# A change to a kernel

A Trainium2 kernel in raw Bass. Each change is traced through the code before it is run; then its result is given, and at the end why.

## The inputs

From the reference program:

~~~python
D_MODEL = 1024
BATCH = 1
SEQ = 512
DEPTH = 1
D_MIX = D_MODEL
D_A = D_MIX // 2
D_B = D_MIX - D_A
HEAD_DIM = 64
N_GROUPS_A = D_A // HEAD_DIM
N_GROUPS_B = D_B // HEAD_DIM
K_SHORT = 3
K_CONFORMER = 31
K_FFN = 3
D_FF = 2816
D_IN = 3 * D_A + 2 * D_B
RMS_EPS = 1e-6
LN_EPS = 1e-5
DEPTH_2 = 2
CHUNK = 64
N_MIXERS = 2
RET_HEADS = 4
RET_DK = D_MODEL // RET_HEADS
RET_DV = 2 * RET_DK
RET_QK = RET_HEADS * RET_DK
RET_VW = RET_HEADS * RET_DV
ROPE_BASE = 10000.0
ATT_HEADS = 16
ATT_DH = D_MODEL // ATT_HEADS
PAST_CHUNKS = 8
BAND_PAST = PAST_CHUNKS * CHUNK
BAND = (PAST_CHUNKS + 1) * CHUNK
MAX_REL = 256
REL_TABLE = MAX_REL + CHUNK
D_FF_2 = 4 * D_MODEL
EPS = 1e-6
_drawn_inputs = setup_inputs
def setup_inputs(seed=0):
    out = dict(first_inputs(seed))
    for name, value in second_inputs(seed + 1).items():
        if name != "x":
            out[name + "_2"] = value
    return out
def setup_inputs(seed=0):
    import zlib
    import numpy as np
    out = dict(_drawn_inputs(seed))
    spreads = {}
    factors = {'ln_b_b': 4.739,
     'ret_gn_g_2': 13.802,
     'att_rel_bias_2': 64.0,
     'mlp_norm_g_2': 4.615,
     'att_w_in_2': 3.485,
     'att_w_out_2': 3.43}
    for name, (base, spread) in spreads.items():
        noise = np.random.default_rng([zlib.crc32(name.encode()), seed]).standard_normal(out[name].shape)
        drawn = base * np.exp(spread * noise) if base else spread * noise
        out[name] = __import__('jax').numpy.asarray(drawn.astype(out[name].dtype))
    for name, factor in factors.items():
        out[name] = (out[name] * factor).astype(out[name].dtype)
    return out
~~~

## The kernel

This version passes the check below. Parts that the changes do not touch are left out, as marked.

~~~python
from contextlib import ExitStack
import concourse.bass as bass
from concourse import mybir
import numpy as np
F32 = mybir.dt.float32
F32R = mybir.dt.float32r
ALU = mybir.AluOpType
ACT = mybir.ActivationFunctionType
P = 128
SEQ = 512
D = 1024
KT = D // P
ST = SEQ // P
# ... lines 14 to 16 left out
TAPS = 31
PADC = TAPS // 2
UPW = SEQ + 2 * PADC
RET_HEADS = 4
ATT_HEADS = 16
MLP_CHUNKS = 4
# ... lines 23 to 40 left out
FIRST_TAP = [0, 0, TENSOR_TAPS + POOL_TAPS, TENSOR_TAPS + POOL_TAPS]
# ... lines 42 to 52 left out
OUT_PIECES = ((0, 0, D), (1, 0, D), (2, 0, D), (3, 0, D // 2), (3, D // 2, D))
OUT_BY_ACT = 3
# ... lines 55 to 58 left out
PACKED = 1280
TURNED = ((4, 0, 512), (5, 512, 512), (6, 1024, 256))
SCORES = {0: (2, 0), 2: (2, 128), 3: (3, 0), 1: (6, 256)}
# ... lines 62 to 70 stand in the diff
IN_A = ("b11", "t2", "t3", "t4")
LAST_TILES = [4, 6, 5, 7, 0, 2, 1, 3]
def begins_of(phases, f):
    return sum(len(BLOCK_KINDS[g]) for g in phases[:phases.index(f)])
# ... lines 75 to 84 left out
class Counts:
    def __init__(self, engine, sems):
        self.engine = engine
# ... lines 88 to 90 left out
    def made(self, sem, k=1):
        self.of[sem].n += k
        self.latest = sem
        return k
    def next(self, sem, k=1):
        self.of[sem].n += k
        return self.of[sem].value()
    def now(self, sem):
        return self.of[sem].value()
    def own(self):
        return self.latest, self.of[self.latest].value()
def build(nc, phases, x_in, w_in, w_out, w_gate, w_up, w_down, ret_w_in, ret_w_out, att_w_in,
# ... lines 103 to 106 left out
    with ctx:
# ... lines 108 to 113 left out
        hh, hl = hid[:, 0, :, :], hid[:, 1, :, :]
# ... lines 115 to 128 left out
        kh, kl = k_parts[:, 0:2, :], k_parts[:, 2:4, :]
# ... lines 130 to 133 left out
        ssq = sb("sum_of_squares", [P, SEQ])
        diag_rows = sb("diagonals", [P, SEQ])
# ... lines 136 to 146 left out
        ps = ctx.enter_context(nc.psum_tensor("ps", [P, 8, SEQ], F32))
# ... lines 148 to 151 left out
        ms, root, rc, t4 = (cols[:, 4 * k:4 * k + 4] for k in range(4))
        ms2, r1c = cols[:, 16:20], cols[:, 20:24]
        mv = cols[:, 24:32].rearrange("p (i c) -> p i c", c=2)
# ... lines 155 to 173 left out
        cos, sin, decay = part(0, SEQ), part(512, SEQ), part(1024, 2, SEQ)
        sg, o_sb, ptf = part(2048, 4, SEQ), part(4096, ST, SEQ), part(6144, PACKED)
        holders = [raw[:, 0, :], raw[:, 1, :], holder_0[:, :], part(7424, 2048)]
        sum_slots = [hid[:, :, 0:2, :], hid[:, :, 2:4, :], third_sum[:, :, :, :]]
        SUM_SLOT = {"d1": 0, "h22": 1, "d2": 2, "d3": 0}
# ... lines 179 to 185 stand in the diff
        def sum_operand(kind, k, cut):
            if kind == "d2":
                return [third_sum[:, n, k, cut] for n in range(2)]
            return [by_tile(sum_slots[SUM_SLOT[kind]][:, n, :, :])[:, k, cut] for n in range(2)]
        acc, g_rows, sq_waste = part(2048, ST, D), part(6148, D), part(7172, D)
# ... lines 191 to 224 left out
        def sem(name):
            sems.append(ctx.enter_context(nc.semaphore(name)))
            return sems[-1]
# ... lines 228 to 247 left out
        unit_taken = sem("unit_taken")
# ... lines 249 to 251 left out
        hi_made = sem("hi_made")
        curve_made = sem("curve_made")
        to_hi = sem("to_hi")
        to_curve = sem("to_curve")
        stats_in = sem("stats_in")
        stats_done = sem("stats_done")
# ... lines 258 to 260 left out
        qk_ready = sem("qk_ready")
        pt_ready = sem("pt_ready")
        p_ready = sem("p_ready")
        s_taken = sem("s_taken")
        o_copied = sem("o_copied")
        dve_step = sem("dve_step")
# ... lines 267 to 307 left out
        sum_made = sem("sum_made")
        sum_hi = sem("sum_hi")
        sum_lo = sem("sum_lo")
        sum_stored = [sem(f"sum_stored{i}") for i in range(4)]
        sum_landed = [sem(f"sum_landed{i}") for i in range(3)]
# ... lines 313 to 318 stand in the diff
        pt_before_att = ST * RET_HEADS if "ret" in phases else 0
        qk_before_att = 2 * RET_HEADS if "ret" in phases else 0
# ... lines 321 to 325 left out
        for kind in plan:
# ... lines 327 to 340 left out
            return psum_half(half)
        raws_before_ret = len([b for b in raw_blocks if b < begins_of(phases, "ret")])
# ... lines 343 to 349 stand in the diff
        own_first = raws_before_ret % 2
        roles = [(2, 3, own_first, 1 - own_first)]
        for _ in range(1, RET_HEADS):
# ... lines 353 to 376 left out
        def landed(name, h):
            slot = holder_of(name, h)
            loads = [load for load in head_loads if holder_of(*load) == slot]
            return holder_landed[slot], 16 * (loads.index((name, h)) + 1)
        own_at = {head_block(name, h): (name, h) for name in ("q", "k", "o0", "o1") for h in range(RET_HEADS)} if "ret" in phases else {}
        def head_of(b):
            return (b - begins_of(phases, "ret") - 2) // 11
        def head_source(b):
# ... lines 385 to 390 stand in the diff
            return begins_of(phases, f)
        def next_prep(f):
            k = phases.index(f) + 1
# ... lines 394 to 399 left out
        def _(sp):
            c = Counts(sp, sems)
            def load(matrix, k0, nk, c0, width):
# ... lines 403 to 405 left out
                dst = raw[:, slot, 0:nk * width].rearrange("p (k c) -> p k c", k=nk)
# ... lines 407 to 409 left out
                sp.dma_start(dst, src).then_inc(w_landed[slot], c.made(w_landed[slot], 16))
# ... lines 411 to 421 left out
            for f in phases:
                if f == "mix":
                    first = raw[:, 0, :].rearrange("p (k c) -> p k c", k=KT)
# ... lines 425 to 476 left out
                if f == "ret":
                    def fetch(name, h):
                        signal, _ = landed(name, h)
                        dst = holders[holder_of(name, h)].rearrange("p (k c) -> p k c", c=256 if name in ("q", "k") else 512)
                        sp.dma_start(dst, head_weights(name, h)).then_inc(signal, 16)
# ... lines 482 to 485 left out
                    def converted(kind, h):
                        sp.wait_ge(w_lo, lows[2 * head_block(kind, h) + 2])
                    def multiplied(kind, h):
                        sp.wait_ge(unit_done, 2 * head_block(kind, h) + 2)
# ... lines 490 to 496 left out
                    for h in range(RET_HEADS):
                        more = h < RET_HEADS - 1
                        if h == 0:
# ... lines 500 to 503 left out
                            for kind in ("d1", "d2", "h22", "d3"):
# ... lines 505 to 508 left out
                                else:
                                    sp.wait_ge(sum_stored[SUM_ROW["d2"]], 16)
                                    fetch_sum("d2")
                        else:
                            converted("o0", h - 1)
                            fetch("b11", h)
                            converted("o1", h - 1)
                            fetch("b21", h)
                        multiplied("d1", h)
                        if h == 0:
                            sp.wait_ge(sum_stored[SUM_ROW["d1"]], 16)
# ... lines 520 to 529 stand in the diff
                                sp.dma_start(decay[:, h, :], decay_c[:, h + 2, :]).then_inc(decay_landed, 16)
                            multiplied("d3", h)
                            fetch_sum("d1")
                        else:
                            converted("d3", h)
                            fetch("o0", h)
                        converted("d4", h)
# ... lines 537 to 544 left out
                if f == "att":
                    def copy_k_lo(t, g):
                        sp.wait_ge(qk_ready, qk_before_att + 4 * g + 2 * t + 2)
# ... lines 548 to 626 left out
        def _(pool):
# ... lines 628 to 636 left out
            def add_to(held, name, h, signal):
                dst = holders[holder_of(held, h)].rearrange("p (k c) -> p k c", c=512)
# ... lines 639 to 707 left out
        def _(pe):
# ... lines 709 to 775 left out
            def spread(parts=1, signal=stats_done, bank=5):
                for i in range(ST):
                    if parts and i % (ST // parts) == 0:
                        pe.wait_ge(stats_in, c.next(stats_in))
                    mm = nc.tensor.matmul(ps[:, bank, P * i:P * (i + 1)], ones[:, :], diag[:, i, :],
                                          start=True, stop=True, skip_group_check=True)
                mm.then_inc(signal, c.made(signal))
# ... lines 783 to 790 left out
            def unit_pair(rhs, nk=KT, order=None, ready=None, fresh=False, across=False, between=None, early=None):
                order = order or list(range(nk))
                late = nk // 2
                for part in (order[:-late], order[-late:]):
                    for n in range(2):
                        if between and n and part[0] != order[0]:
                            between()
                        first = part[0] == order[0]
# ... lines 799 to 893 left out
            for f in phases:
# ... lines 895 to 940 left out
                if f == "ret":
# ... lines 942 to 946 left out
                    def sum_ready(kind, h):
                        if kind == "h22" or kind == "d1" and h == 0:
                            pe.wait_ge(sum_lo, SUM_ROW[kind] + 1)
                        else:
                            pe.wait_ge(sum_landed[SUM_SLOT[kind]], 16 * {"d1": 2 * h, "d2": h + 1, "d3": 2 * h + 1}[kind])
                    def head_quarter(kind, h):
# ... lines 953 to 964 stand in the diff
                                if half == 0 and k == 0 and kind in SUM_SLOT:
                                    sum_ready(kind, h)
                                mm = product(ps[:, bank, :], head_operand(kind, k, slice(P * half, P * (half + 1))), [t[:, k, :] for t in w],
                                             kind in ("h11", "d1", "h21") and k == 0, kind in ("h22", "h21", "d4") and k == 3)
# ... lines 969 to 972 left out
                    def head_scores():
                        pe.wait_ge(qk_ready, c.next(qk_ready, 2))
                        pe.wait_ge(sum_lo, len(SUM_ROW))
                        for j in range(ST):
                            n = SEQ - P * j
                            for t in range(2):
                                mm = product(ps[:, 4 + j, 0:n], [v[:, t, P * j:P * (j + 1)] for v in (kh, kl)],
                                             [v[:, t, P * j:SEQ] for v in (qh, ql)], t == 0, t == 1)
                            mm.then_inc(scores_done, c.made(scores_done))
                    def head_mix(h, tiles):
                        for i in tiles:
                            if i % 2 == 0:
                                pe.wait_ge(v_made, 4 * h + i + 2)
# ... lines 986 to 992 left out
                    def head_turn():
                        pe.wait_ge(o_copied, c.next(o_copied, 2))
                        pe.wait_ge(p_ready, c.next(p_ready, 4))
                        for j in range(4):
                            for i in range(ST):
                                mm = nc.tensor.transpose(ps[:, 4 + j, P * i:P * (i + 1)],
# ... lines 999 to 1022 stand in the diff
                        head_turn()
                        if more:
                            unit8(X, fresh=2, bank=2)
                            unit8(X, fresh=3, bank=3)
                        unit4(H, 4, ready=hid_ready, fresh=2 if more else 0)
# ... lines 1028 to 1141 left out
        def _(act):
# ... lines 1143 to 1147 left out
            def convert(n=1):
                for _ in range(n):
                    halves = c.of[w_hi].n
                    if halves >= 2 * n_blocks:
                        return
                    b = halves // 2
                    if b >= 2 and halves % 2 == 0 and not held:
                        if by_rows(b) != by_rows(b - 2):
                            held.append(b)
                            continue
                        if by_rows(b):
                            act.wait_ge(half_used, [by_rows(before) for before in range(b - 1)].count(True))
                    convert_half()
                    if held:
                        held.clear()
                        convert_half()
# ... lines 1164 to 1195 left out
            def unit_ended():
                act.wait_ge(unit_done, c.next(unit_done))
                c.unit.n += 1
            def after_unit():
                unit_ended()
                convert()
            def make_root():
                act.wait_ge(to_curve, c.next(to_curve))
                nc.scalar.activation(root, ms, ACT.Sqrt).then_inc(curve_made, c.made(curve_made))
# ... lines 1205 to 1285 left out
            def taken():
# ... lines 1287 to 1329 left out
            for f in phases:
                nxt = next_prep(f)
                if f == "mix":
                    make_roots()
                    for u in range(MIX_UNITS):
                        after_unit()
                        for g in taps_after(u + 1):
                            for m in range(2):
                                last = nc.scalar.activation(tap_w[:, g % 4, m, :], ident[:, :], ACT.Copy,
                                                            scale=prow("conv_b_w", 4 * g + 2 + m))
                            last.then_inc(taps_made, c.made(taps_made))
                        if u in LONG_BEHIND:
                            t = LONG_BEHIND[u]
                            act.wait_ge(u_ready, 1)
                            for n in range(POOL_TAPS):
                                k = TENSOR_TAPS + n
                                nc.scalar.activation(long_piece[t - 2][n], upad[:, t, k:k + SEQ], ACT.Copy,
                                                     scale=prow("conv_b_w", 4 * k + t)).then_inc(long_scaled, 1)
                        if u in APAD_BEHIND:
# ... lines 1349 to 1352 left out
                            for k in range(3):
                                nc.scalar.activation(short_piece[t % 2][k], apad[:, t, k:k + SEQ], ACT.Copy,
                                                     scale=prow("conv_a_w", 4 * k + t)).then_inc(short_scaled, 1)
# ... lines 1356 to 1377 left out
                if f == "ffn":
# ... lines 1379 to 1383 left out
                    def chunk(i, tiles=8, prepare=None, first=False, spreads=False):
                        for b in range(tiles // 2):
# ... lines 1386 to 1396 left out
                            for t in range(2):
# ... lines 1398 to 1400 left out
                                elif t == 0:
                                    act.wait_ge(unit_taken, c.unit.value(0))
                                    nc.scalar.activation(ps[:, 4, 0:256], even_sq[:, 0:256], ACT.Copy)
                                    nc.scalar.activation(combined_hi[:, 0, b, :], even_sq[:, 0:256], ACT.Copy).then_inc(
                                        even_made, c.made(even_made))
                                else:
# ... lines 1407 to 1409 left out
                                    nc.scalar.activation(hh[:, b, :], ps[:, 5, :], ACT.Copy).then_inc(odd_made, c.made(odd_made))
# ... lines 1411 to 1420 left out
                    chunk(0, first=True)
                    chunk(1, spreads="att" in phases)
                    chunk(2, 6, nxt)
# ... lines 1424 to 1450 stand in the diff
                        for j in range(4):
                            act.wait_ge(turned, c.next(turned))
                            nc.scalar.activation(hh[:, 4 + j, :], ps[:, 4 + j, :], ACT.Copy, scale=prow("ret_gn_g_2", 4 * h + j)).then_inc(
                                hi_made, c.made(hi_made))
                    def head(h, prepare=None):
                        more = h < RET_HEADS - 1
# ... lines 1457 to 1504 stand in the diff
                            rotated_hi(kh, "k", h + 1)
                        out_units4(prepare)
                    def scale_far(k0):
                        for k in range(4):
                            nc.scalar.activation(by_tile(ps[:, 6:8, :])[:, k, :], x[:, k0 + k, 256:512], ACT.Copy, scale=prow("mix_norm_g_2", k0 + k)).then_inc(
                                scaled_x, c.made(scaled_x))
                    def position_sum_hi(kind):
                        n = SUM_ROW[kind]
                        act.wait_ge(sum_made, sums_upto[kind])
# ... lines 1514 to 1531 stand in the diff
                if f in ("mlp0", "mlp1"):
# ... lines 1533 to 1541 left out
                    def odd_tile(j):
# ... lines 1543 to 1545 left out
                        nc.scalar.activation(hh[:, j, :], hval[:, 1, :], ACT.Square).then_inc(odd_made, c.made(odd_made))
                    def chunk(i, prepare=None, first=False):
                        turn = first_turn(f) + i
                        if turn == rows_turn + TURN_X_IN + 1:
                            act.wait_ge(x_read, 2 * ST)
# ... lines 1551 to 1682 left out
            i, first, end = OUT_PIECES[OUT_BY_ACT]
# ... lines 1684 to 1686 left out
        def _(dve):
# ... lines 1688 to 1706 left out
            def diagonals(col, spread=True, parts=1):
                if parts > 1:
                    for i in range(ST):
                        V.tensor_scalar(diag[:, i, :], ident[:, :], col[:, i:i + 1], None, ALU.mult).then_inc(
                            stats_in, c.made(stats_in))
                    return
                each = bass.AP(ident[:, :].tensor, ident[:, :].offset, [ident[:, :].ap[0], [0, ST], [1, P]])
                of = bass.AP(col.tensor, col.offset, [col.ap[0], [1, ST], [0, P]])
                V.tensor_tensor(diag, each, of, ALU.mult).then_inc(stats_in, c.made(stats_in))
                if spread:
                    dve.wait_ge(stats_done, c.next(stats_done))
# ... lines 1718 to 1976 left out
            for f in phases:
                nxt = next_prep(f)
                if f == "mix":
                    factor_rows()
                    conv_at = list(FIRST_TAP)
                    def conv(pair, taps):
                        for _ in range(taps):
                            for t in (2 * pair, 2 * pair + 1):
# ... lines 1985 to 1988 left out
                                first, last = k == FIRST_TAP[t], k == TAPS - 1
# ... lines 1990 to 2133 left out
                if f == "ret":
                    dve.wait_ge(stats_done, c.next(stats_done))
                    V.tensor_scalar(r1c, ps[:, 4, 0:ST], 1.0 / D, EPS, ALU.mult, ALU.add).then_inc(dve_step, c.made(dve_step))
                    V.tensor_scalar(ms2, ps[:, 4, ST:2 * ST], 1.0 / D, None, ALU.mult).then_inc(dve_step, c.made(dve_step))
                    dve.wait_ge(dve_step, c.now(dve_step))
                    V.scalar_tensor_tensor(ms, r1c, EPS, ms2, ALU.mult, ALU.add).then_inc(to_curve, c.made(to_curve))
                    dve.wait_ge(to_curve, c.now(to_curve))
                    refine()
                    def rope(bank):
# ... lines 2143 to 2170 stand in the diff
                            dve.wait_ge(scaled_x, 4)
                        elif kind == "d3":
                            dve.wait_ge(scaled_x, 8)
                        else:
                            dve.wait_ge(sum_made, c.now(sum_made))
                        k0, cut, op = {"w": (0, near, ALU.add), "d2": (0, far, ALU.subtract), "d1": (0, near, ALU.add),
                                       "h22": (4, near, ALU.add), "d3": (0, near, ALU.subtract)}[kind]
                        made = held if kind == "w" else by_tile(sum_rows[SUM_ROW[kind]])
                        for k in range(4):
                            V.scalar_tensor_tensor(made[:, k, :], x[:, k0 + k, cut], prow("mix_norm_g_2", k0 + k), held[:, k, :], ALU.mult, op).then_inc(
                                sum_made, c.made(sum_made))
                    def position_sum_lo(kind):
# ... lines 2183 to 2185 left out
                        V.tensor_tensor(sum_made_in[n][:, 1, :, :], sum_rows[n], sum_made_in[n][:, 0, :, :].bitcast(F32), ALU.subtract).then_inc(
                            sum_lo, c.made(sum_lo))
                    def score_lo(j):
                        cut = slice(BY_KEY[j], BY_KEY[j] + SEQ - P * j)
                        dve.wait_ge(hi_made, c.next(hi_made))
                        V.tensor_tensor(ptl[:, cut], ps[:, 4 + j, 0:SEQ - P * j], pth[:, cut].bitcast(F32), ALU.subtract).then_inc(
                            pt_ready, c.made(pt_ready))
                    def score(h, j):
                        if j == 0 and h >= 2:
                            dve.wait_ge(decay_landed, 16 * (h - 1))
                        dve.wait_ge(scores_done, c.next(scores_done))
                        n = SEQ - P * j
                        V.tensor_tensor(ps[:, 4 + j, 0:n], ps[:, 4 + j, 0:n], decay[:, h % 2, 0:n], ALU.mult).then_inc(to_hi, c.made(to_hi))
                    def unit_ended():
                        dve.wait_ge(unit_done, c.next(unit_done))
                        c.unit.n += 1
                    third_added = [ptf[:, 0:SEQ], ptf[:, SEQ:2 * SEQ]]
                    def keep_product(bank, dst):
                        unit_ended()
                        V.tensor_copy(dst, ps[:, bank, :]).then_inc(unit_taken, c.made(unit_taken))
                    def value_sum(s):
# ... lines 2207 to 2223 stand in the diff
                    def mixed_stats():
                        for i in range(ST):
                            dve.wait_ge(o_copied, c.next(o_copied))
                            V.bn_stats(bn, o_sb[:, i, :]).then_inc(dve_step, c.made(dve_step))
                            dve.wait_ge(dve_step, c.now(dve_step))
# ... lines 2229 to 2234 stand in the diff
                                               ALU.subtract, ALU.mult).then_inc(p_ready, c.made(p_ready))
                    def turned_lo(h):
                        for j in range(4):
                            dve.wait_ge(hi_made, c.next(hi_made))
                            V.scalar_tensor_tensor(hl[:, 4 + j, :], ps[:, 4 + j, :], prow("ret_gn_g_2", 4 * h + j), hh[:, 4 + j, :].bitcast(F32),
                                                   ALU.mult, ALU.subtract).then_inc(hid_ready, c.made(hid_ready))
                    def scale_x(tiles):
                        for d in tiles:
# ... lines 2243 to 2267 stand in the diff
                        dve.wait_ge(*c.own())
                        value_sum(0)
# ... lines 2270 to 2289 stand in the diff
                            rope_lo(qh, ql)
                        turned_lo(h)
                        if more:
# ... lines 2293 to 2329 stand in the diff
                    def relu(u):
                        dve.wait_ge(unit_done, c.next(unit_done))
# ... lines 2332 to 2491 left out
    half = D // RET_HEADS // 2
# ... lines 2493 to 2527 left out
~~~

## The check

Each version is built for the chip and then run in the instruction-level simulator with its race detector on. The run must end, and the outputs must be finite and agree with the reference within bounds. A version can fail by a data race, a semaphore race, a deadlock, NaN or inf, wrong values, a read of memory that it has not written, or a refusal by the build. The simulator fills memory that was never written with NaN and refuses most reads of bytes that still belong to an earlier tile.

## Change 1, to the kernel above

~~~diff
--- before.py
+++ after.py
@@ -62,9 +62,13 @@
 K4_ORDER = [0, 2, 1, 3, 4, 6, 5, 7]
 NATURAL = list(range(KT))
 QUARTERS = ("b11", "b21", "t1", "b22", "t2", "t3", "t4")
-HEAD_QUARTERS = ("h11", "d1", "h22", "d2", "d3", "h21", "d4")
+FIRST_QUARTERS = ("h11", "h21", "d1", "h22", "d2", "d3", "d4")
+HEAD_QUARTERS = ("h11", "d1", "h22", "d2", "h21", "d3", "d4")
+LAST_QUARTERS = ("h11", "d1", "h22", "d2", "d3", "h21", "d4")
+def quarters_of(h):
+    return FIRST_QUARTERS if h == 0 else HEAD_QUARTERS if h < RET_HEADS - 1 else LAST_QUARTERS
 BY_VECTOR = ("t2", "t4")
-HEAD_BLOCKS = [kind for h in range(RET_HEADS) for kind in (*HEAD_QUARTERS, *["own"] * (4 if h < RET_HEADS - 1 else 2))]
+HEAD_BLOCKS = [kind for h in range(RET_HEADS) for kind in (*quarters_of(h), *["own"] * (4 if h < RET_HEADS - 1 else 2))]
 BLOCK_KINDS = {"mix": ["raw"] * 14, "ffn": (["raw"] * 8 + list(QUARTERS)) * 2 + ["raw"] * 10, "ret": ["own"] * 2 + HEAD_BLOCKS, "att": ["raw"] * 16,
                "mlp0": (["raw"] * 4 + list(QUARTERS)) * MLP_CHUNKS, "mlp1": (["raw"] * 4 + list(QUARTERS)) * MLP_CHUNKS}
 ADDED_TO = {"b11": (0, 0), "b21": (0, 0), "t1": (1, 1), "b22": (0, 1), "t2": (0, 1), "t3": (1, 1), "t4": (1, 0)}
@@ -179,7 +183,9 @@
         SUM_ROW = {"d1": 0, "d2": 1, "h22": 2, "d3": 3}
         sum_made_in = [hid[:, :, 2 * t:2 * t + 2, :] for t in (0, 2, 1, 3)]
         sum_rows = [o_sb[:, 2:4, :], ps[:, 6:8, :], o_sb[:, 0:2, :], ps[:, 6:8, :]]
+        rotated = ptf[:, 0:2 * SEQ].rearrange("p (a c) -> p a c", a=2)
         root_guess = ps[:, 5, 0:ST]
+        first_root_guess = ps[:, 4, 2 * ST:3 * ST]
         def by_tile(view):
             return view.rearrange("p a (b c) -> p (a b) c", c=256)
         sums_upto = {"w": 4, "d2": 8, "d1": 12, "h22": 16, "d3": 20}
@@ -313,6 +319,7 @@
         v_hi = sem("v_hi")
         v_made = sem("v_made")
         gate_made = sem("gate_made")
+        r1_copied = sem("r1_copied")
         root_refined = sem("root_refined")
         gate_scaled = sem("gate_scaled")
         turned_before_att = 4 * RET_HEADS if "ret" in phases else 0
@@ -343,7 +350,7 @@
         def head_block(kind, h):
             first = begins_of(phases, "ret")
             if kind in HEAD_QUARTERS:
-                return first + 2 + 11 * h + HEAD_QUARTERS.index(kind)
+                return first + 2 + 11 * h + quarters_of(h).index(kind)
             if kind in ("q", "k"):
                 return first + "qk".index(kind) + (11 * (h - 1) + 9 if h else 0)
             return first + 2 + 11 * h + (9 if h < RET_HEADS - 1 else 7) + ("o0", "o1").index(kind)
@@ -385,6 +392,10 @@
             if plan[b] == "own":
                 return holders[holder_of(*own_at[b])]
             return holders[roles[head_of(b)][{"h11": 2, "d1": 0, "h22": 1, "d2": 0, "d3": 1, "h21": 3, "d4": 0}[plan[b]]]]
+        def quarter_taken(kind, h, half):
+            return 2 * head_block(kind, h) + 1 + half
+        def gate_bank(h):
+            return 2 if h else 4
         def first_turn(f):
             return plan[:begins(f)].count("b11")
         def begins(f):
@@ -520,10 +531,10 @@
                             sp.wait_ge(sum_stored[SUM_ROW["d3"]], 16)
                         fetch_sum("d3")
                         if more:
+                            converted("h21", h)
+                            fetch("q", h + 1)
                             converted("d3", h)
-                            fetch("q", h + 1)
                             fetch("k", h + 1)
-                            converted("h21", h)
                             fetch("o0", h)
                             if h < RET_HEADS - 2:
                                 sp.wait_ge(pt_ready, ST * (h + 1))
@@ -953,12 +964,18 @@
                         n0 = 2 * head_block("h11", h)
                         w = weights(c.unit.n // 2 % 2, 512)
                         for half in range(2):
-                            taken = {"h11": n0 - (1 if h else 2), "d1": n0, "h22": n0 + 3 + half, "d3": n0 + 7 + half, "d4": n0 + 9 + half}
-                            if kind in taken:
-                                pe.wait_ge(unit_taken, taken[kind])
+                            behind = {"h22": "d1", "h21": "h22", "d3": "d2", "d4": "d3"}
+                            if kind == "h11":
+                                pe.wait_ge(unit_taken, n0 - (1 if h else 2))
+                            elif kind == "d1":
+                                pe.wait_ge(unit_taken, n0)
+                            elif kind == "h21" and h == 0:
+                                pe.wait_ge(r1_copied, 1)
+                            elif kind in behind:
+                                pe.wait_ge(unit_taken, quarter_taken(behind[kind], h, half))
+                            bank = half + (0 if kind in ("h11", "d2", "d3", "d4") else 2)
                             if kind == "h21":
-                                pe.wait_ge(v_made, 4 * h + 2)
-                            bank = half + (0 if kind in ("h11", "d2", "d3", "d4") else 2)
+                                bank = gate_bank(h) + half
                             for k in range(4):
                                 if half == 0 and k % 2 == 0:
                                     pe.wait_ge(w_lo, low(1 + k // 2))
@@ -999,24 +1016,31 @@
                                                          o_sb[:, i, P * j:P * (j + 1)], ident[:, :])
                             mm.then_inc(turned, c.made(turned))
                     first_units(order, double=True)
+                    spread()
                     for h in range(RET_HEADS):
                         more = h < RET_HEADS - 1
                         head_quarter("h11", h)
-                        if h == 0:
-                            spread()
+                        if h:
+                            head_scores()
                         else:
-                            head_scores()
+                            head_quarter("h21", h)
                         head_quarter("d1", h)
                         head_quarter("h22", h)
                         if h == 0:
                             head_scores()
                         head_quarter("d2", h)
+                        if more and h:
+                            head_quarter("h21", h)
                         head_quarter("d3", h)
+                        if more:
+                            head_quarter("d4", h)
                         pe.wait_ge(pt_ready, c.next(pt_ready, 4))
                         head_mix(h, (0, 1))
-                        head_quarter("h21", h)
+                        if not more:
+                            head_quarter("h21", h)
                         head_mix(h, (2, 3))
-                        head_quarter("d4", h)
+                        if not more:
+                            head_quarter("d4", h)
                         if more:
                             unit8(X, fresh=1, bank=0)
                             unit8(X, fresh=1, bank=1)
@@ -1424,27 +1448,26 @@
                 if f == "ret":
                     def rotated_hi(dst, name, h):
                         act.wait_ge(unit_taken, 2 * head_block(name, h) + 2)
-                        nc.scalar.activation(dst[:, :, :], sg[:, 0:2, :], ACT.Copy).then_inc(hi_made, c.made(hi_made))
+                        nc.scalar.activation(dst[:, :, :], rotated, ACT.Copy).then_inc(hi_made, c.made(hi_made))
                     def scores_hi(tiles):
                         for j in tiles:
                             n = SEQ - P * j
                             hi_of(pth[:, BY_KEY[j]:BY_KEY[j] + n], ps[:, 4 + j, 0:n])
                     def value_tile_hi(h, s):
-                        act.wait_ge(unit_taken, 2 * head_block("h11", h) + 7 + s)
+                        act.wait_ge(unit_taken, quarter_taken("d2" if s < 2 else "d3", h, s % 2))
                         if h == 0:
                             act.wait_ge(sum_stored[SUM_ROW["d2" if s < 2 else "d3"]], 16)
-                        bank = (2, 3, 4, 5)[s]
-                        nc.scalar.activation(hh[:, 4 + s, :], ps[:, bank, :], ACT.Copy, scale=rc[:, s:s + 1]).then_inc(v_hi, c.made(v_hi))
+                        nc.scalar.activation(hh[:, 4 + s, :], ps[:, 4 + s % 2, :], ACT.Copy, scale=rc[:, s:s + 1]).then_inc(v_hi, c.made(v_hi))
                     def copy_mixed(tiles):
                         for i in tiles:
                             act.wait_ge(mixed_done, c.next(mixed_done))
                             nc.scalar.activation(o_sb[:, i, :], ps[:, 6 + i % 2, :], ACT.Copy).then_inc(o_copied, c.made(o_copied))
                     def gate_curve(h, s):
-                        act.wait_ge(unit_taken, 2 * head_block("h11", h) + 11 + s)
+                        act.wait_ge(unit_taken, quarter_taken("h21" if s < 2 else "d4", h, s % 2))
                         nc.scalar.activation(sg[:, s, :], sg[:, s, :], ACT.Silu, scale=rc[:, s:s + 1]).then_inc(gate_made, c.made(gate_made))
-                    def scale_gate(h, tiles):
+                    def scale_gate(h):
                         act.wait_ge(root_refined, h + 2)
-                        for s in tiles:
+                        for s in range(ST):
                             act.wait_ge(gate_made, 4 * h + s + 1)
                             nc.scalar.activation(sg[:, s, :], sg[:, s, :], ACT.Copy, scale=t4[:, s:s + 1]).then_inc(gate_scaled, c.made(gate_scaled))
                     def turned_hi(h):
@@ -1457,48 +1480,62 @@
                         after_unit()
                         after_unit()
                         if h:
-                            scores_hi((0, 1))
+                            scores_hi(range(ST))
                         after_unit()
                         after_unit()
                         if h:
-                            scores_hi((2, 3))
-                        after_unit()
-                        after_unit()
-                        if h == 0:
+                            after_unit()
+                            after_unit()
+                        else:
+                            unit_ended()
+                            unit_ended()
                             scores_hi(range(ST))
+                            convert(2)
                         after_unit()
                         after_unit()
                         value_tile_hi(h, 0)
                         value_tile_hi(h, 1)
                         after_unit()
                         after_unit()
-                        value_tile_hi(h, 2)
-                        value_tile_hi(h, 3)
-                        copy_mixed((0, 1))
-                        after_unit()
-                        after_unit()
-                        copy_mixed((2, 3))
-                        gate_curve(h, 0)
-                        make_root()
-                        gate_curve(h, 1)
                         if more:
-                            after_unit()
-                            after_unit()
+                            if h:
+                                gate_curve(h, 0)
+                                gate_curve(h, 1)
+                                after_unit()
+                                after_unit()
+                            value_tile_hi(h, 2)
+                            value_tile_hi(h, 3)
+                            unit_ended()
+                            unit_ended()
+                            if h == 0:
+                                gate_curve(h, 0)
+                                gate_curve(h, 1)
                             gate_curve(h, 2)
                             gate_curve(h, 3)
-                            scale_gate(h, range(ST))
+                            copy_mixed(range(ST))
+                            convert(2)
+                            make_root()
+                            scale_gate(h)
                             after_unit()
                             after_unit()
                             rotated_hi(qh, "q", h + 1)
                         else:
+                            value_tile_hi(h, 2)
+                            value_tile_hi(h, 3)
+                            copy_mixed((0, 1))
+                            after_unit()
+                            after_unit()
+                            copy_mixed((2, 3))
+                            gate_curve(h, 0)
+                            make_root()
+                            gate_curve(h, 1)
                             unit_ended()
                             gate_curve(h, 2)
-                            scale_gate(h, (0, 1, 2))
                             unit_ended()
                             gate_curve(h, 3)
-                            scale_gate(h, (3,))
+                        turned_hi(h)
+                        if not more:
                             convert(2)
-                        turned_hi(h)
                         if more:
                             after_unit()
                             after_unit()
@@ -1514,18 +1551,20 @@
                         nc.scalar.activation(sum_made_in[n][:, 0, :, :], sum_rows[n], ACT.Copy).then_inc(sum_hi, c.made(sum_hi))
                     make_root()
                     scale_far(4)
+                    make_root()
                     after_unit()
                     after_unit()
                     rotated_hi(qh, "q", 0)
+                    after_unit()
+                    after_unit()
                     position_sum_hi("d1")
                     position_sum_hi("d2")
                     after_unit()
                     after_unit()
-                    make_root()
+                    rotated_hi(kh, "k", 0)
                     position_sum_hi("h22")
                     act.wait_ge(sum_lo, SUM_ROW["d2"] + 1)
                     scale_far(0)
-                    rotated_hi(kh, "k", 0)
                     position_sum_hi("d3")
                     for h in range(RET_HEADS):
                         head(h, None if h < RET_HEADS - 1 else nxt)
@@ -2143,28 +2182,28 @@
                         dve.wait_ge(unit_done, c.next(unit_done))
                         dve.wait_ge(unit_done, c.next(unit_done))
                         a, b = ps[:, bank, :], ps[:, bank + 1, :]
-                        V.tensor_tensor(sg[:, 1, :], a, sin, ALU.mult).then_inc(dve_step, c.made(dve_step))
-                        V.tensor_tensor(sg[:, 0, :], b, sin, ALU.mult).then_inc(dve_step, c.made(dve_step))
+                        V.tensor_tensor(rotated[:, 1, :], a, sin, ALU.mult).then_inc(dve_step, c.made(dve_step))
+                        V.tensor_tensor(rotated[:, 0, :], b, sin, ALU.mult).then_inc(dve_step, c.made(dve_step))
                         V.tensor_tensor(a, a, cos, ALU.mult).then_inc(dve_step, c.made(dve_step))
                         V.tensor_tensor(b, b, cos, ALU.mult).then_inc(dve_step, c.made(dve_step))
                         dve.wait_ge(dve_step, c.now(dve_step))
-                        V.tensor_tensor(sg[:, 0, :], a, sg[:, 0, :], ALU.subtract).then_inc(dve_step, c.made(dve_step))
-                        V.tensor_tensor(sg[:, 1, :], b, sg[:, 1, :], ALU.add).then_inc(unit_taken, c.made(unit_taken, 2))
+                        V.tensor_tensor(rotated[:, 0, :], a, rotated[:, 0, :], ALU.subtract).then_inc(dve_step, c.made(dve_step))
+                        V.tensor_tensor(rotated[:, 1, :], b, rotated[:, 1, :], ALU.add).then_inc(unit_taken, c.made(unit_taken, 2))
                         c.unit.n += 2
                     def rope_lo(hi, lo):
                         dve.wait_ge(hi_made, c.next(hi_made))
-                        V.tensor_tensor(lo[:, :, :], sg[:, 0:2, :], hi[:, :, :].bitcast(F32), ALU.subtract).then_inc(qk_ready, c.made(qk_ready))
+                        V.tensor_tensor(lo[:, :, :], rotated, hi[:, :, :].bitcast(F32), ALU.subtract).then_inc(qk_ready, c.made(qk_ready))
                         dve.wait_ge(*c.own())
                     rc2 = t4
-                    def refine_root():
+                    def refine_root(guess):
                         dve.wait_ge(curve_made, c.next(curve_made))
-                        V.reciprocal(root_guess, root).then_inc(dve_step, c.made(dve_step))
+                        V.reciprocal(guess, root).then_inc(dve_step, c.made(dve_step))
                         dve.wait_ge(dve_step, c.now(dve_step))
-                        V.tensor_tensor(ms2, root_guess, ms, ALU.mult).then_inc(dve_step, c.made(dve_step))
+                        V.tensor_tensor(ms2, guess, ms, ALU.mult).then_inc(dve_step, c.made(dve_step))
                         dve.wait_ge(dve_step, c.now(dve_step))
-                        V.scalar_tensor_tensor(ms2, root_guess, -0.5, ms2, ALU.mult, ALU.mult).then_inc(dve_step, c.made(dve_step))
+                        V.scalar_tensor_tensor(ms2, guess, -0.5, ms2, ALU.mult, ALU.mult).then_inc(dve_step, c.made(dve_step))
                         dve.wait_ge(dve_step, c.now(dve_step))
-                        V.scalar_tensor_tensor(rc2, ms2, 1.5, root_guess, ALU.add, ALU.mult).then_inc(root_refined, c.made(root_refined))
+                        V.scalar_tensor_tensor(rc2, ms2, 1.5, guess, ALU.add, ALU.mult).then_inc(root_refined, c.made(root_refined))
                     def position_sum(kind):
                         near, far, held = slice(0, 256), slice(256, 512), by_tile(ps[:, 6:8, :])
                         if kind == "w":
@@ -2207,17 +2246,16 @@
                         half = s % 2
                         unit_ended()
                         if s < 2:
-                            V.tensor_tensor(ps[:, 2 + half, :], third_added[half], ps[:, half, :], ALU.subtract).then_inc(unit_taken, c.made(unit_taken))
+                            V.tensor_tensor(ps[:, 4 + half, :], third_added[half], ps[:, half, :], ALU.subtract).then_inc(unit_taken, c.made(unit_taken))
                         else:
                             V.tensor_tensor(ps[:, 4 + half, :], sg[:, s, :], ps[:, half, :], ALU.subtract).then_inc(unit_taken, c.made(unit_taken))
                     def value_lo(s):
-                        bank = (2, 3, 4, 5)[s]
                         dve.wait_ge(v_hi, c.next(v_hi))
-                        V.scalar_tensor_tensor(hl[:, 4 + s, :], ps[:, bank, :], rc[:, s:s + 1], hh[:, 4 + s, :].bitcast(F32),
+                        V.scalar_tensor_tensor(hl[:, 4 + s, :], ps[:, 4 + s % 2, :], rc[:, s:s + 1], hh[:, 4 + s, :].bitcast(F32),
                                                ALU.mult, ALU.subtract).then_inc(v_made, c.made(v_made))
-                    def gate_sum(half):
+                    def gate_sum(h, half):
                         unit_ended()
-                        V.tensor_tensor(sg[:, half, :], sg[:, half, :], ps[:, 2 + half, :], ALU.add).then_inc(unit_taken, c.made(unit_taken))
+                        V.tensor_tensor(sg[:, half, :], sg[:, half, :], ps[:, gate_bank(h) + half, :], ALU.add).then_inc(unit_taken, c.made(unit_taken))
                     def gate_copy(half):
                         unit_ended()
                         V.tensor_copy(sg[:, 2 + half, :], ps[:, half, :]).then_inc(unit_taken, c.made(unit_taken))
@@ -2229,6 +2267,15 @@
                             V.bn_aggr(mv[:, i, :], bn).then_inc(dve_step, c.made(dve_step))
                             dve.wait_ge(dve_step, c.now(dve_step))
                         V.tensor_scalar(ms, mv[:, :, 1], EPS, None, ALU.add).then_inc(to_curve, c.made(to_curve))
+                    def normalised():
+                        dve.wait_ge(root_refined, c.now(root_refined))
+                        for i in range(ST):
+                            V.tensor_scalar(o_sb[:, i, :], o_sb[:, i, :], mv[:, i, 0:1], rc2[:, i:i + 1],
+                                            ALU.subtract, ALU.mult).then_inc(dve_step, c.made(dve_step))
+                    def multiplied(i):
+                        dve.wait_ge(dve_step, c.now(dve_step))
+                        dve.wait_ge(gate_made, 4 * (RET_HEADS - 1) + i + 1)
+                        V.tensor_tensor(o_sb[:, i, :], o_sb[:, i, :], sg[:, i, :], ALU.mult).then_inc(p_ready, c.made(p_ready))
                     def gated(i):
                         dve.wait_ge(gate_scaled, c.next(gate_scaled))
                         V.scalar_tensor_tensor(o_sb[:, i, :], o_sb[:, i, :], mv[:, i, 0:1], sg[:, i, :],
@@ -2243,25 +2290,20 @@
                             V.tensor_tensor(x[:, d, :], x[:, d, :], ssq[:, :], ALU.mult).then_inc(dve_step, c.made(dve_step))
                     def head(h, prepare=None):
                         more = h < RET_HEADS - 1
-                        keep_product(0, sg[:, 0, :])
-                        keep_product(1, sg[:, 1, :])
                         if h:
-                            score(h, 0)
-                            score(h, 1)
-                            score_lo(0)
-                        keep_product(2, sg[:, 2, :])
-                        keep_product(3, sg[:, 3, :])
-                        if h:
-                            score_lo(1)
-                            score(h, 2)
-                            score(h, 3)
+                            keep_product(0, sg[:, 0, :])
+                            keep_product(1, sg[:, 1, :])
+                            for j in range(ST):
+                                score(h, j)
+                            for j in range(ST):
+                                score_lo(j)
+                            keep_product(2, sg[:, 2, :])
+                            keep_product(3, sg[:, 3, :])
                         else:
                             for j in range(ST):
                                 score(h, j)
-                            score_lo(0)
-                            score_lo(1)
-                        score_lo(2)
-                        score_lo(3)
+                            for j in range(ST):
+                                score_lo(j)
                         dve.wait_ge(pt_ready, c.now(pt_ready))
                         keep_product(2, third_added[0])
                         keep_product(3, third_added[1])
@@ -2270,20 +2312,32 @@
                         value_sum(1)
                         value_lo(0)
                         value_lo(1)
+                        if more and h:
+                            gate_sum(h, 0)
+                            gate_sum(h, 1)
                         value_sum(2)
                         value_sum(3)
                         value_lo(2)
                         value_lo(3)
-                        if h == 0:
-                            scale_x(range(0, 4))
-                        gate_sum(0)
-                        gate_sum(1)
-                        mixed_stats()
-                        gate_copy(0)
-                        refine_root()
-                        gate_copy(1)
-                        for i in range(ST):
-                            gated(i)
+                        if more:
+                            gate_copy(0)
+                            gate_copy(1)
+                            if h == 0:
+                                scale_x(range(0, 2))
+                            mixed_stats()
+                            refine_root(root_guess)
+                            for i in range(ST):
+                                gated(i)
+                        else:
+                            gate_sum(h, 0)
+                            gate_sum(h, 1)
+                            mixed_stats()
+                            gate_copy(0)
+                            refine_root(root_guess)
+                            normalised()
+                            gate_copy(1)
+                            for i in range(ST):
+                                multiplied(i)
                         dve.wait_ge(p_ready, c.now(p_ready))
                         if more:
                             rope(0)
@@ -2293,37 +2347,44 @@
                             rope(2)
                             rope_lo(kh, kl)
                         if h == 0:
-                            scale_x(range(4, KT))
+                            scale_x(range(2, KT))
                             dve.wait_ge(dve_step, c.now(dve_step))
                         out_units4(prepare)
                     diagonals(rc, spread=False)
+                    V.tensor_copy(ms, r1c).then_inc(to_curve, c.made(to_curve))
                     position_sum("w")
                     position_sum("d2")
+                    refine_root(first_root_guess)
+                    dve.wait_ge(root_refined, c.now(root_refined))
                     dve.wait_ge(stats_done, c.next(stats_done))
                     V.tensor_copy(r_bc[:, :], ps[:, 5, :]).then_inc(dve_step, c.made(dve_step))
                     dve.wait_ge(dve_step, c.now(dve_step))
+                    diagonals(rc2, spread=False)
                     dve.wait_ge(tab_landed, 48)
                     for t in (cos, sin):
                         V.tensor_tensor(t, t, r_bc[:, :], ALU.mult).then_inc(dve_step, c.made(dve_step))
                     dve.wait_ge(*c.own())
                     rope(0)
                     position_sum("d1")
+                    dve.wait_ge(stats_done, c.next(stats_done))
+                    V.tensor_copy(ssq[:, :], ps[:, 5, :]).then_inc(r1_copied, c.made(r1_copied))
                     rope_lo(qh, ql)
+                    rope(2)
                     position_sum_lo("d1")
+                    position_sum("h22")
                     position_sum_lo("d2")
-                    V.tensor_copy(ms, r1c).then_inc(to_curve, c.made(to_curve))
-                    position_sum("h22")
-                    refine_root()
-                    dve.wait_ge(root_refined, c.now(root_refined))
-                    diagonals(rc2, spread=False)
+                    rope_lo(kh, kl)
+                    keep_product(0, sg[:, 0, :])
+                    keep_product(1, sg[:, 1, :])
+                    dve.wait_ge(unit_taken, c.now(unit_taken))
+                    gate_sum(0, 0)
+                    gate_sum(0, 1)
                     position_sum_lo("h22")
-                    rope(2)
+                    keep_product(2, sg[:, 2, :])
+                    keep_product(3, sg[:, 3, :])
                     position_sum("d3")
-                    rope_lo(kh, kl)
                     position_sum_lo("d3")
-                    dve.wait_ge(stats_done, c.next(stats_done))
-                    V.tensor_copy(ssq[:, :], ps[:, 5, :]).then_inc(dve_step, c.made(dve_step))
-                    dve.wait_ge(dve_step, c.now(dve_step))
+                    dve.wait_ge(r1_copied, 1)
                     for h in range(RET_HEADS):
                         head(h, None if h < RET_HEADS - 1 else nxt)
                 if f in ("mlp0", "mlp1"):
~~~

### Trace

1. The hunks in order:
   - Quarter orders per head, with `quarters_of`, `HEAD_BLOCKS` and `head_block` following them.
   - Names: `rotated` (ptf columns 0..1023), `first_root_guess` (bank 4, columns 8..11), `r1_copied`, `quarter_taken`, `gate_bank` (4 for head 0, else 2).
   - SP: `q` is fetched after `h21` is converted, `k` and `o0` after `d3`.
   - PE: new waits, `spread()` before the heads, `h21` and `d4` moved.
   - ACT: rotated data from ptf, value tiles in banks 4 and 5, reordered head and prelude.
   - DVE: the same moves, `normalised`/`multiplied` for the last head, reordered prelude.

2. Does each engine issue quarters in block order?
   - Head 0 on PE runs h11, h21, d1, h22, scores, d2, d3, d4, which is FIRST_QUARTERS.
   - Heads 1 and 2 run h11, scores, d1, h22, d2, h21, d3, d4, which is HEAD_QUARTERS.
   - Head 3 has d3, mix, h21, mix, d4, which is LAST_QUARTERS.
   - DVE for head 0 takes h11 and h21 (`keep_product`, `gate_sum(0, ...)`) and d1 in the prelude, then h22, d2, d3, d4. That is 14 halves, and `unit_taken` matches.

3. ACT conversions: head 0 has two `after_unit` calls in the prelude for h11, then 2 (h21), 2 (d1), `convert(2)` (h22), 2 (d2), 2 (d3) and `convert(2)` (d4). The total is 14. Heads 1 and 2 also give 14. No half is skipped.

4. SP fetch: is the holder of `q` free once `h21` is converted? In heads 1 and 2 `d3` (role 1) comes after `h21`, while roles 2 and 3 are free by then. The old order put `q` before `converted("h21", h)`, so `q` was not in role 3. Whether it is role 2 or role 1 stands in `holder_of` and the roles loop, which are left out. The printed lines show no conflict.

5. PSUM waits on PE.
   - Head 0 `h21` writes banks 4 and 5 after `pe.wait_ge(r1_copied, 1)`; that increment is on the copy out of bank 5, and `first_root_guess` in bank 4 was finished earlier on DVE.
   - `head_scores` then overwrites banks 4 to 7 after `sum_lo` reaches 4; the d3 increment follows both `gate_sum` calls on DVE.
   - `d2` has no wait of its own, but `h22` already waited for d1 to be taken, which implies h11.
   - In heads 1 and 2 `h21` enters banks 2 and 3 after h22 is taken into `third_added`. `d3` waits on d2 and `d4` on d3, half by half.

6. Value tiles now share bank 4 for s=0 and 2, and bank 5 for s=1 and 3. `value_sum(2)` follows `value_lo(0)` and `value_lo(1)`, each of which waits `v_hi`, so both ACT reads and DVE reads are over. `head_mix` uses 6 and 7. Nothing overlaps.

7. `rotated` against `third_added`, the same ptf bytes: `rope(2)` follows `rope_lo(qh, ql)`, which waited `hi_made` and ends with its own wait. The h22 products are written after `rope_lo(kh, kl)`. At head end `rope(0)` follows both `value_sum` reads. Every reader in the printed lines is closed; what an earlier phase left in ptf is not printed.

8. Square roots: `V.tensor_copy(ms, r1c)` raises `to_curve` to its second value before `position_sum("w")`. ACT runs `make_root`, `scale_far(4)`, `make_root`, so `w` gets its 4 `scaled_x` increments and `refine_root(first_root_guess)` its `curve_made`. `diagonals(rc2)` comes after the first `stats_done` and the copy of bank 5, so neither `diag` nor bank 5 is overwritten early.

9. Prelude cycle? PE needs for `spread` only `stats_in`, issued before `rope(0)`. DVE waits its `stats_done` before `rope_lo(q)`; ACT meanwhile does `rotated_hi(q)` after `unit_taken`. ACT then passes k, d1 and d2 hi, h11, and `rotated_hi(k)`. DVE reaches `rope_lo(k)` needing just that. `h21` needs `r1_copied`, already given. `position_sum("d3")` needs `scaled_x` 8, given after `sum_made` 16 and `sum_lo` 2, both earlier on DVE. No cycle appears in the printed lines; SP's first fetch of `h21` is not printed.

10. `position_sum("h22")` now precedes `position_sum_lo("d2")`. It reads banks 6 and 7 on DVE after only `sum_made`. ACT's `position_sum_hi("d2")` reads the same banks after `sum_made` 12. Formerly the d2 low part, which needs ACT's result, stood between them. No data hazard arises, since both only read and h22 writes `o_sb[:, 0:2, :]`. By the Trainium skill's PSUM page, ScalarE and VectorE reads of one bank and quadrant at once also collide on the chip. No printed line orders the two reads, so this is a possible bank conflict, if the check counts reader against reader. `scale_far(0)`, which writes these banks, waits both `sum_made` 16 and `sum_lo` 2, so the write is ordered.

11. Last head: `normalised` waits `root_refined` and updates `o_sb`. `multiplied(i)` waits `dve_step` and `gate_made` 12+i+1, and ACT gives tiles in order 0, 1, 2, 3. `p_ready` still rises by 4. `scale_gate` is no longer called there, and no one waits on `gate_scaled` for that head. The result (o-mean)·rc2·gate is the same product as before.

12. `scale_x` uses `ssq` after `r1_copied` is waited. Tiles 0, 1 and then 2 to 7 are covered once each.

13. Weighing: counts, values and banks agree throughout. The riskiest access is the h22 read of banks 6 and 7 beside ACT's d2 read; it touches no byte that either side writes, and the later write is closed by `act.wait_ge(sum_lo, SUM_ROW["d2"] + 1)`. The forecast is a pass, with the read-against-read bank conflict as the main way to fail.

Verdict before the run: it passes the check (chance of passing: 60 in 100).

### Result

The version failed with a data race.

~~~text
PsumBankConflict: PSUM bank conflict (core 0): DVE READ(ps) and the earlier Activation READ(ps) both use PSUM bank 6, partitions 0-31, and nothing orders them: the earlier instruction is Activation instruction #346 and engine DVE is only synchronized with Activation instructions through #345.
Prior Instruction I-12698 : ACT Activation wait:S[sum_made]>=8 out=[dt.float32r@hid_set+2048:[[8192, 128], [1, 1024]]] in=[dt.float32@ps_set+3072:[[4096, 128], [1, 1024]], 0, 1, 0] func=ActivationFunctionType.Copy  update:S[sum_hi]++1
Current Instruction I-15936 : DVE TensorScalarPtr wait:S[sum_made]>=12 out=[dt.float32@work_set+4096:[[9472, 128], [1, 256]]] in=[dt.float32@x_set+2048:[[4096, 128], [1, 256]], dt.float32@prm_set+52:[[286, 128], [1, 1]], dt.float32@ps_set+3072:[[4096, 128], [1, 256]]] op0=AluOpType.mult reverse0=False op1=AluOpType.add reverse1=False apply_transpose=False is_tensor_scalar_addr=False is_scalar_tensor_tensor=True is_tensor_tensor_scan=False negate_second_output=False  update:S[sum_made]++1
~~~

## Trying a fix

Step 10 found it: the Activation read behind sum_made>=8 is position_sum_hi("d2"), and the DVE read behind sum_made>=12 is position_sum("h22"), both in bank 6. DVE's knowledge through #345 comes from the d1 part; #346 is d2. Putting position_sum_lo("d2") first restores the wait.

~~~diff
--- before.py
+++ after.py
@@ -2372,6 +2372,6 @@
                     rope(2)
                     position_sum_lo("d1")
+                    position_sum_lo("d2")
                     position_sum("h22")
-                    position_sum_lo("d2")
                     rope_lo(kh, kl)
                     keep_product(0, sg[:, 0, :])
~~~

The low part of d2 needs ACT's high part, so both ACT reads of banks 6 and 7 end before h22 reads them. ACT issues that high part directly after d1's, which DVE already awaits, so no cycle is added, and every count keeps its total. The d3 step already follows `scaled_x`. The remaining risk is a second fault hidden so far, in the moved head quarters, the conversions or the fetch of `q`. Chance of passing: 68 in 100.

The patched version failed with a data race.

~~~text
RaceCondition: Single-core race (core 0)
WRITE(ps) without proper synchronization with prior op READ(ps) which is DVE instruction #591, but this WRITE is only synchronized with DVE instructions through #590.
Prior Instruction I-15998 : DVE TensorScalarPtr wait:S[v_hi]>=1 out=[dt.float32r@hid_set+6144:[[8192, 128], [1, 512]]] in=[dt.float32@ps_set+2048:[[4096, 128], [1, 512]], dt.float32@cols_set+8:[[64, 128], [1, 1]], dt.float32@hid_set+2048:[[8192, 128], [1, 512]]] op0=AluOpType.mult reverse0=False op1=AluOpType.subtract reverse1=False apply_transpose=False is_tensor_scalar_addr=False is_scalar_tensor_tensor=True is_tensor_tensor_scan=False negate_second_output=False  update:S[v_made]++1
[cut]
~~~

### A second try, on top of the first

The bank conflict is gone; a fault it hid now shows. Instruction #591, which waits v_hi>=1 and reads ps_set+2048, is `value_lo(0)` reading bank 4. The message is cut before the writer, but it is likely `value_sum(2)`. The change maps tiles 0 and 2 to bank 4, and tiles 1 and 3 to bank 5. The two `value_sum` calls before #591 are #589 and #590. DVE learns of #590 through `unit_taken`, ACT and v_hi, which fits the message; nothing DVE waits for proves that #591 has read. Step 6 took the queue order as enough. The repair must await the low parts before reusing either bank. One wait on `v_made` after `value_lo(1)` covers both banks in every head. The printed `gate_copy` and root writes already follow waits.

~~~diff
--- before.py
+++ after.py
@@ -2313,4 +2313,5 @@
                         value_lo(0)
                         value_lo(1)
+                        dve.wait_ge(v_made, c.now(v_made))
                         if more and h:
                             gate_sum(h, 0)
~~~

`v_made` reaches 4h+2 from instructions already issued on DVE, so the wait cannot block, changes no count, and proves the reads of banks 4 and 5 finished before `value_sum(2)` and `value_sum(3)` write them. Elsewhere `gate_copy` follows `value_sum` through PE's `unit_taken` wait, and `root_guess` follows the `dve_step` waits. Heads 1 to 3, the fetch of `q` and the holders in left-out lines remain untested and may hide a further fault. Chance of passing: 66 in 100.

The patched version passed the check.

The run confirms that both hunks together pass; it was not run on a chip. The first hunk alone failed on the second fault, and the second hunk was not run alone. The patch cures the faults but gives up starting `position_sum("h22")` before d2's low part. In heads 1 and 2 the new wait also holds back both `gate_sum` calls, which do not need it.

The first try speaks of "both ACT reads", but ACT's d2 high part is one instruction that reads banks 6 and 7. That DVE's knowledge through #345 comes from the d1 part rests on a left-out wait line. The writer in the second message is cut off; that it is `value_sum(2)` is inferred from the printed code and from the wait that cleared the message.

## Why change 1 failed

The rule, from the first message and the PSUM page, is that two engines must not use one bank and quadrant at once, reads included. Before the change, `position_sum_lo("d2")` stood ahead of `position_sum("h22")`. It subtracts the high part that ACT writes, so it must follow ACT's read; its wait line is left out.

The second message reports a write that no wait orders after an earlier DVE read of the same bytes, here `value_lo(0)` on bank 4. The old kernel kept the four value tiles in banks 2 to 5, one each, so no value tile was written over another.

The first kind of fault could go wrong on a chip too. The PSUM page measured overlapping ScalarE and VectorE reads raising `PSUM_COLLISION`, with mostly wrong data. Overlap in this kernel was not run.

The trace in hindsight. Step 10 reached the exact pair, then let it go: "if the check counts reader against reader". Yet the cited page includes reads against reads. Step 13 repeated the error by resting on "it touches no byte that either side writes"; the rule goes by bank and quadrant, not by bytes.

Step 10's `sum_made` 12 for ACT's d2 read holds by program order. The read's own wait is 8, as `sums_upto` gives, but ACT reaches it only after d1's 12 because `position_sum_hi("d1")` precedes it.

Step 6 said that the "DVE reads are over" before `value_sum(2)`. The `v_hi` waits finish only ACT's reads; `value_lo` still has its own read to make after its wait. The first try's run stopped on that read, and the patched version waits for `v_made` before the banks are reused.

To carry over. When a reorder moves an instruction ahead of the one that waited for another engine, check every PSUM bank it reads or writes against that engine's outstanding reads as well as its writes. When a change makes tiles share a bank, look for a wait that covers the last read of the old tile, on the same engine too.
